# A change to a kernel

A Trainium2 kernel in raw Bass for eight cores. Each change is traced through the code before it is run; then its result is given, and at the end why.

## The inputs

From the reference program:

~~~python
D_MODEL = 2048
BATCH = 4
SEQ = 2048
DEPTH = 1
DEC_BATCH = 128
DEC_SEQ = 8
D_MIX = D_MODEL
GDN_DK = 128
GDN_DV = 128
GDN_HEADS = (D_MIX // 2) // GDN_DV
GDN_QK = GDN_HEADS * GDN_DK
GDN_V = GDN_HEADS * GDN_DV
GDN_CONV_CH = 2 * GDN_QK + GDN_V
SSM_P = 64
SSM_N = 128
SSM_GROUPS = 2
SSM_DI = D_MIX - GDN_V
SSM_HEADS = SSM_DI // SSM_P
SSM_BC = SSM_GROUPS * SSM_N
SSM_CONV_CH = SSM_DI + 2 * SSM_BC
CONV_W = 4
CHUNK = 64
D_FF = -(-8 * D_MODEL // (3 * 256)) * 256
EPS = 1e-6
SPLITS = [GDN_CONV_CH, GDN_V, GDN_HEADS, GDN_HEADS, SSM_DI, SSM_CONV_CH, SSM_HEADS]
D_IN_PROJ = sum(SPLITS)
def setup_inputs(seed: int = 0) -> dict:
    key = jax.random.key(seed)
    ks = jax.random.split(key, 32)
    f32 = jnp.float32
    nrm = lambda k, shape, s: jax.random.normal(k, shape, f32) * s
    def inv_softplus_dt(k, n):
        dt = jnp.exp(jax.random.uniform(k, (DEPTH, n), f32, float(np.log(1e-3)), float(np.log(1e-1))))
        return dt + jnp.log(-jnp.expm1(-dt))
    return {
        'x_prompt': nrm(ks[0], (BATCH, SEQ, D_MODEL), 1.0),
        'x_sample': nrm(ks[1], (DEC_BATCH, DEC_SEQ, D_MODEL), 1.0),
        'state_gdn_conv': nrm(ks[2], (DEPTH, DEC_BATCH, CONV_W - 1, GDN_CONV_CH), 1.0),
        'state_gdn': nrm(ks[3], (DEPTH, DEC_BATCH, GDN_HEADS, GDN_DK, GDN_DV), 0.05),
        'state_ssm_conv': nrm(ks[4], (DEPTH, DEC_BATCH, CONV_W - 1, SSM_CONV_CH), 1.0),
        'state_ssm': nrm(ks[5], (DEPTH, DEC_BATCH, SSM_HEADS, SSM_P, SSM_N), 0.1),
        'attn_norm_w': 1.0 + nrm(ks[6], (DEPTH, D_MODEL), 0.02),
        'w_in': nrm(ks[7], (DEPTH, D_MODEL, D_IN_PROJ), D_MODEL ** -0.5),
        'gdn_conv_w': nrm(ks[8], (DEPTH, CONV_W, GDN_CONV_CH), 0.5),
        'gdn_A_log': jnp.log(jax.random.uniform(ks[9], (DEPTH, GDN_HEADS), f32, 1.0, 16.0)),
        'gdn_dt_bias': inv_softplus_dt(ks[10], GDN_HEADS),
        'gdn_norm_w': 1.0 + nrm(ks[11], (DEPTH, GDN_DV), 0.02),
        'ssm_conv_w': nrm(ks[12], (DEPTH, CONV_W, SSM_CONV_CH), 0.5),
        'ssm_conv_b': nrm(ks[13], (DEPTH, SSM_CONV_CH), 0.02),
        'ssm_A_log': jnp.log(jax.random.uniform(ks[14], (DEPTH, SSM_HEADS), f32, 1.0, 16.0)),
        'ssm_dt_bias': inv_softplus_dt(ks[15], SSM_HEADS),
        'ssm_D': 1.0 + nrm(ks[16], (DEPTH, SSM_HEADS), 0.1),
        'ssm_norm_w': 1.0 + nrm(ks[17], (DEPTH, SSM_DI), 0.02),
        'w_out': nrm(ks[18], (DEPTH, D_MIX, D_MODEL), D_MIX ** -0.5),
        'ffn_norm_w': 1.0 + nrm(ks[19], (DEPTH, D_MODEL), 0.02),
        'w_gate': nrm(ks[20], (DEPTH, D_MODEL, D_FF), D_MODEL ** -0.5),
        'w_up': nrm(ks[21], (DEPTH, D_MODEL, D_FF), D_MODEL ** -0.5),
        'w_down': nrm(ks[22], (DEPTH, D_FF, D_MODEL), D_FF ** -0.5),
        'final_norm_w': 1.0 + nrm(ks[23], (D_MODEL,), 0.02),
    }
~~~

## The kernel

This version passes the check below. Parts that the changes do not touch are left out, as marked.

~~~python
import numpy as np
import concourse.bass as bass
import concourse.mybir as mybir
from contextlib import ExitStack
from concourse.bass_utils import run_bass_kernel_spmd
F32 = mybir.dt.float32
BF16 = mybir.dt.bfloat16
ALU = mybir.AluOpType
AF = mybir.ActivationFunctionType
AX = mybir.AxisListType
D = 2048
DIN = 6688
# ... lines 13 to 15 left out
EPSV = 1e-6
HW_ = 4 + NT
CHE = [(1024, 344), (1368, 344), (1712, 336)]
CHP = [(0, 344), (344, 344), (688, 336)] + CHE
TCH = [(0, 512), (512, 512), (1024, 128)]
NFB = 4
UNITS = [('g', h) for h in range(8)] + [('b', 0), ('s', 0, 0), ('s', 0, 1), ('b', 1), ('s', 1, 0), ('s', 1, 1)]
NU = len(UNITS)
LEVELS = (16, 32, 64)
def unit_blocks(u):
    un = UNITS[u]
    if un[0] == 'g':
        return [(8 + un[1], 'K', True), (16 + un[1], 'V', True), (un[1], 'Q', False)]
    if un[0] == 'b':
        return [(32 + un[1], 'K', True), (34 + un[1], 'Q', False)]
    b = 24 + 4 * un[1] + 2 * un[2]
    return [(b, 'K', True), (b + 1, 'V', True)]
def unit_gates(u):
    un = UNITS[u]
    if un[0] == 'g':
        return [un[1]]
    if un[0] == 'b':
        return []
    b = 8 + 4 * un[1] + 2 * un[2]
    return [b, b + 1]
def chunks(u, j):
    return CHP if unit_blocks(u)[j][2] else CHE
WORD = []
for _u in range(NU):
# ... lines 45 to 50 stand in the diff
    def add(self, eng, step, us, rank, after=(), ring=None, until=None, table=None):
        assert (eng, step) not in self.nodes, (eng, step)
        self.nodes[eng, step] = (us, rank, after, ring, until, table)
    def lists(self):
        nodes, done, free, table = self.nodes, {}, {}, None
        held = {r: [] for r in self.rings}
        left = {k: 0 for k in nodes}
        users = {}
        for k, (us, rank, after, ring, until, tab) in nodes.items():
            for d in after:
# ... lines 61 to 66 stand in the diff
        def begin(k):
            t = 0.0
            for d in nodes[k][2]:
                t = max(t, done[d[:2]] + (d[2] if len(d) > 2 else 0.0) + (HOP if d[0] != k[0] else 0.0))
            return t
        for k in ready:
            at[k] = begin(k)
        while ready:
            best = None
            for k in ready:
                us, rank, after, ring, until, tab = nodes[k]
                t = max(at[k], free.get(k[0], 0.0))
                if ring:
                    h = held[ring]
                    if len(h) >= self.rings[ring]:
                        e = h[-self.rings[ring]]
                        if e not in done:
                            continue
# ... lines 85 to 91 stand in the diff
            _, k, t = best
            us, rank, after, ring, until, tab = nodes[k]
            if ring:
                held[ring].append(until)
            if tab:
                table = tab
            done[k] = t + us
            free[k[0]] = t + us
            out[k[0]].append(k[1])
            ready.remove(k)
            for n in users.get(k, []):
                left[n] -= 1
                if left[n] == 0:
                    at[n] = begin(n)
                    ready.append(n)
        assert len(done) == len(nodes), [k for k in nodes if k not in done][:20]
        self.end = done
        return out
def period(u, a):
    return 100.0 * (2 * u + a)
FMN = {}
for _u in range(NU):
    for _j in range(len(unit_blocks(_u))):
        FMN[_u, _j] = len(FMN)
FMO = {n: uj for uj, n in FMN.items()}
# ... lines 117 to 123 left out
def before(u, j):
    kind = unit_blocks(u)[j][1]
    for v in range(u - 2, -1, -2):
        for i, x in enumerate(unit_blocks(v)):
            if x[1] == kind:
                return v, i
    return None
def s_before(u):
    return u - 1 if UNITS[u - 1][0] == 's' else u - 2
P, A, V, S, L = 'pe', 'act', 'dve', 'sp', 'pool'
def plan_dense(p, u):
    un = UNITS[u]
    nb = len(unit_blocks(u))
    for j in range(nb):
        k, n = WNUM['fm', u, j], FMN[u, j]
        nc_ = len(chunks(u, j))
        for c in range(nc_):
            r = period(u - 1, 1 if un[0] == 'g' and j == 2 else 0) + 60 + j
            if u == 0:
                r = -500.0 + c
            for q in range(4):
                w = [(L, ('w', k), 9.0)] if c == 0 and q == 0 else []
                if q:
                    w.append((P, ('fm', u, j, c, q - 1)))
                elif c:
                    w.append((P, ('fm', u, j, c - 1, 3)))
                if c == 0 and q == 0 and before(u, j):
                    w.append((P, done_with(*before(u, j))))
                if u == 0 and q == 0:
# ... lines 153 to 158 stand in the diff
                w.append((A, ('tap', u, j, c - 1, 0)))
            us = 0.62
            if c == nc_ - 1:
                us = 0.8
                if n >= 3:
                    w.append((P, ('ft', *FMO[n - 3])))
            p.add(A, ('tap', u, j, c, 0), us, r, w)
            for i in (1, 2, 3):
                p.add(V, ('tap', u, j, c, i), 0.58, r, [((A if i == 1 else V), ('tap', u, j, c, i - 1))])
        r = period(u - 1, 1 if un[0] == 'g' and j == 2 else 0) + 61 + j
        p.add(S, ('hst', n), 0.1, r, [(P, ('fs', *FMO[n - 2]))] if n >= 2 else [])
# ... lines 170 to 175 stand in the diff
            w.append((V, ('fs', *FMO[n - 2])))
        if n >= 4:
            w.append((S, ('spill', FMO[n - 4][0]), 2.0))
        p.add(A, ('fs', u, j), 1.2, r, w)
        p.add(V, ('fs', u, j), 1.1, r, [(A, ('fs', u, j))])
        p.add(P, ('ft', u, j), 0.15, r, [(A, ('fs', u, j)), (A, ('tap', u, j, nc_ - 1, 0))], 'D', (A, ('ft', u, j)))
        w = [(P, ('ft', u, j))]
        if n >= 2:
            w.append((S, ('ft', *FMO[n - 2]), 2.0))
        p.add(A, ('ft', u, j), 0.3, r, w)
        p.add(S, ('ft', u, j), 0.2, r, [(A, ('ft', u, j))])
        for a in (0, 1) if unit_blocks(u)[j][2] else (1,):
            w = [(V, ('tap', u, j, nc_ - 1 if a else 2, 3))]
            p.add(A, ('silu', u, j, a), 1.05, period(u, a) - 70 + j, w, table='silu')
    r = period(u - 1, 1 if un[0] == 'g' else 0) + 65
    for k in range(len(unit_gates(u))):
        kw, zi = WNUM['z', u, k], unit_gates(u)[k]
        for q in range(3):
            for i in range(4 if q < 2 else 1):
                w = []
                if i:
                    w = [(P, ('z', u, k, q, i - 1))]
                elif q:
                    w = [(P, ('z', u, k, q - 1, 3))]
                else:
                    w = [(L, ('w', kw), 9.0)]
                if u == 0 and i == 0:
                    w += [(A, ('nT', 16, 0)), (V, ('nT', 16, 1))]
                if i == 0 and q < 2:
                    if u == 0:
                        w.append((V, ('sums',)))
                    if u >= 9:
                        w.append((V, ('gend',)))
                    if u >= 12:
                        w.append((A, ('ym', 10, 15)))
                    if u in (2, 3, 4, 5, 6, 7):
                        w.append((V, ('f5', u - 2, 3)))
                if q == 2 and zi >= 2:
                    w.append((S, ('spill', [x for x in range(u) if zi - 2 in unit_gates(x)][0]), 2.0))
                p.add(P, ('z', u, k, q, i), 0.9, r, w, 'D' if i == 0 else None, (V, ('zc', u, k, q)))
# ... lines 216 to 219 left out
    p.add(S, ('spill', u), 0.1 * len(w), period(u, 1) - 50, [(A, ('sils', u))])
def plan_weights(p):
    for k, (kind, u, j) in enumerate(WORD):
# ... lines 223 to 225 left out
        if k >= 3:
            kind_, u_, j_ = WORD[k - 3]
            w.append((P, ('fs', u_, j_) if kind_ == 'fm' else ('z', u_, j_, 2, 0)))
        p.add(L, ('w', k), 1.2, 0.0, w)
def plan_gdn(p, u):
    last = u == 7
    for a in (0, 1):
        r = period(u, a) - 60
        for tg in (2 * a, 2 * a + 1):
# ... lines 235 to 252 left out
        for tg in (2 * a, 2 * a + 1):
# ... lines 254 to 261 left out
            p.add(P, ('gram', u, tg), 0.9, r + 1, w, 'R', (V, ('nt', u, tg)))
            w = [(P, ('gram', u, tg)), (A, ('dt', u, tg))]
# ... lines 264 to 283 left out
        for tg in (2 * a, 2 * a + 1):
# ... lines 285 to 310 left out
        for tg in (2 * a, 2 * a + 1):
# ... lines 312 to 388 left out
        for tg in range(4):
# ... lines 390 to 395 left out
        for tg in (2, 3):
# ... lines 397 to 467 left out
        p.add(A, ('y', u, t), 0.5, r + 3, [(V, ('yz', u, t))])
    p.add(P, ('hend', u), 0.25, r + 5, [(V, ('hu', u, 15))] + ([(S, ('hend', v), 2.0)] if v else []), 'R', (A, ('hend', u)))
    p.add(A, ('hend', u), 0.4, r + 5, [(P, ('hend', u))])
    p.add(S, ('hend', u), 0.1, r + 5, [(A, ('hend', u))])
    if un[2] == 1:
        p.add(V, ('yr', u), 0.2, r + 6, [(A, ('y', u, 15)), (A, ('y', u - 1, 15))] + ([(A, ('ym', 10, 15))] if u == 13 else []))
        p.add(A, ('yr', u), 0.6, r + 6, [(V, ('yr', u))], table='exp')
        for t in range(8, 16):
            w = [(A, ('yr', u))]
            if t > 8:
                w.append((P, ('ym', u, t - 1)))
            elif u == 13:
                w.append((P, ('ym', 10, 15)))
            p.add(A, ('ym', u, t), 1.0, r + 6, w)
            w = [(A, ('ym', u, t))]
            if t >= 10:
                w.append((S, ('ym', u, t - 2), 2.0))
            elif u == 13:
                w.append((S, ('ym', 10, t + 6), 2.0))
            p.add(P, ('ym', u, t), 0.45, r + 6, w, 'R', (V, ('ym', u, t)))
            p.add(V, ('ym', u, t), 0.7, r + 6, [(P, ('ym', u, t))])
            p.add(S, ('ym', u, t), 0.1, r + 6, [(V, ('ym', u, t))])
def plan_start(p):
# ... lines 491 to 496 stand in the diff
        for kq in (0, 1):
            p.add(P, ('nT', t, kq), 0.5, r, [(V, ('norm', t))] + ([(P, ('nT', t, 0))] if kq else []), 'R', ((A, V)[kq], ('nT', t, kq)))
            p.add((A, V)[kq], ('nT', t, kq), 1.1, r, [(P, ('nT', t, kq))])
# ... lines 500 to 506 stand in the diff
    p.add(P, ('cum',), 0.8, r, [(V, ('ga',))], 'R', (V, ('cum',)))
    p.add(P, ('rest',), 0.8, r, [(V, ('ga',))], 'R', (V, ('rest',)))
    p.add(P, ('tot',), 0.8, r, [(V, ('ga',))], 'R', (A, ('tot',)))
    p.add(P, ('sums',), 1.0, r, [(V, ('ga',))], 'R', (V, ('sums',)))
    p.add(A, ('eg0',), 0.6, r, [(P, ('cum',))], table='exp')
    p.add(A, ('tot',), 0.6, r, [(P, ('tot',))], table='exp')
    p.add(A, ('egls',), 0.9, r, [(P, ('sums',))], table='exp')
    p.add(V, ('cum',), 1.2, r, [(P, ('cum',)), (A, ('eg0',))])
    p.add(V, ('rest',), 0.8, r, [(P, ('rest',)), (A, ('sc1',))])
    p.add(V, ('sums',), 1.8, r, [(P, ('sums',)), (A, ('egls',)), (V, ('cum',)), (V, ('rest',))])
    p.add(P, ('rows',), 0.6, r, [(V, ('sums',))], 'R', (A, ('rows',)))
    p.add(A, ('rows',), 0.6, r, [(P, ('rows',))])
    p.add(A, ('xwc',), 0.5, r, [(V, ('sums',))], table='exp')
    p.add(S, ('grow',), 0.4, r, [(A, ('rows',)), (A, ('xwc',))])
DEND = [(P, ('z', 13, k, 2, 0)) for k in (0, 1)] + [(P, ('fs', 13, j)) for j in (0, 1)]
DFREE = [(V, ('zc', 13, k, q)) for k in (0, 1) for q in range(3)] + [(A, ('ft', 13, j)) for j in (0, 1)]
def plan_sample_gdn(p):
    r = period(13, 1) + 30
    p.add(S, ('sin',), 0.6, r, DEND + [(S, ('spill', 7), 2.0)])
    for h in range(8):
        w = [(S, ('stl', h - 1), 5.0)] if h else [(S, ('sin',))]
        if h >= 3:
            w.append((S, ('sts', h - 3), 6.0))
# ... lines 530 to 602 left out
def plan_sample_ssm(p):
    r = period(13, 1) + 60
    p.add(S, ('sbcl',), 0.1, r, DEND + [(S, ('spill', 13), 2.0)])
    p.add(S, ('x2',), 0.2, r + 50, [(S, ('spill', 13), 3.0), (S, ('ft', 13, 0), 3.0), (S, ('ft', 13, 1), 3.0), (V, ('fs', 13, 1))])
    send = [(V, ('ym', 13, 15)), (S, ('ym', 13, 15), 2.0), (S, ('hend', 13), 2.0)]
    p.add(S, ('ssl',), 0.4, r, send + [(S, ('spill', 13), 2.0)])
# ... lines 609 to 698 left out
    def at(self, *event):
        if self.known is None:
            return self.sem('pe_step'), 1
        name, value = self.known[event]
        return self.sem(name), value
# ... lines 704 to 709 left out
        before, self.held[k] = self.held[k], what
        self.where[what] = self.banks[k]
        return self.banks[k], before
    def of(self, *what):
        return self.where[what]
def v3(ap, a):
    return ap.rearrange("p (a b) -> p a b", a=a)
def build(known):
# ... lines 718 to 764 left out
    def rows_of(d, t0, n):
        return bass.AP(d.tensor, t0 * PITCH, [[128, 128], [PITCH, n], [1, 128]])
    def diag_of(d, n, t0=0):
        return bass.AP(d.tensor, t0 * PITCH, [[2064, n], [128, 16], [1, 16]])
# ... lines 769 to 775 left out
    PB_ = [es.enter_context(nc.psum_tensor("pb%d" % i, [128, 512], F32)) for i in range(8)]
    C = Counts(nc, es, known)
    PSD = Ring([b[:, :] for b in PB_[0:3]])
    PSR = Ring([b[:, :] for b in PB_[3:6]])
    PSU = Ring([PB_[0][:, :], PB_[2][:, :]])
    GOB = PB_[1][:, :]
    SC, OB = PB_[6][:, :], PB_[7][:, :]
# ... lines 783 to 868 left out
    AB3 = v3(M.take("ab", 17 * 32), 17)
# ... lines 870 to 982 left out
    def buf(u, j):
        b, kind, full = unit_blocks(u)[j]
        return CVB[kind, u % 2]
    def tok(u, j, t):
        b, kind, full = unit_blocks(u)[j]
        o = t if full else t - 8
        return buf(u, j)[:, o * 128:(o + 1) * 128]
    def cflat(u, j):
        return CW3[:, unit_blocks(u)[j][0], :]
# ... lines 992 to 1004 left out
    def pe_prog(pe):
        def bank(ring, *what):
            b, held = ring.take(*what)
            if held is not None:
                pe.wait_ge(*C.at(*held))
            return b
        def put(ins, *what):
            ins.then_inc(C.inc('pe_step', 'ps', *what))
        def tr4(what, srcs):
            b = bank(PSR, *what)
# ... lines 1015 to 1017 left out
        def mm4(what, lh, rh):
            b = bank(PSR, *what)
# ... lines 1020 to 1022 left out
        def setup():
            pe.wait_ge(*C.at('setup_rows'))
            pe.wait_ge(*C.at('ident'))
            b = bank(PSR, 'cw')
# ... lines 1027 to 1029 left out
            b = bank(PSR, 'nw')
# ... lines 1031 to 1033 left out
        def nT(t, kq):
            pe.wait_ge(*C.at('xn', t))
            pe.wait_ge(*C.at('idb'))
            b = bank(PSR, 'hT', t, kq).bitcast(BF16)
            for i in range(8):
                k = kq * 8 + i
                ins = pe.transpose(tl(b, i), tl(XNB[t % 2], k), IDB)
            put(ins, 'hT', t, kq)
        def fm(u, j, c, q):
            k = WNUM['fm', u, j]
            W3 = v3(WB[k % 3], 16)
            t0, n = chunks(u, j)[c]
            if q == 0:
                if c == 0:
                    pe.wait_ge(*C.at('w', k))
                if u == 0:
                    last = -(-(t0 + n) // 128) - 1
# ... lines 1051 to 1053 left out
                b = bank(PSD, 'fm', u, j, c)
            else:
                b = PSD.of('fm', u, j, c)
            for kc in range(4 * q, 4 * q + 4):
                ins = pe.matmul(b[:, 0:n + 4], W3[:, kc, :], hT3[:, kc, t0:t0 + n + 4], start=(kc == 0), stop=(kc == 15))
            if q == 3:
                put(ins, 'fm', u, j, c)
        def fs(u, j):
            n = FMN[u, j]
            W3 = v3(WB[WNUM['fm', u, j] % 3], 16)
            if u == 0 and j == 0:
                pe.wait_ge(*C.at('hT', 16, 0))
                pe.wait_ge(*C.at('hT', 16, 1))
            b = bank(PSD, 'fs', u, j)
            for kc in range(16):
                pe.matmul(b[:, 0:128], W3[:, kc, :], hT3[:, kc, 4 + 2048:4 + NT], start=(kc == 0), stop=(kc == 15))
            pe.wait_ge(*C.at('hst', n))
            put(pe.transpose(b[:, 128:176], HSTB[n % 2][0:48, :], ID[0:48, 0:48]), 'fs', u, j)
        def ft(u, j):
            n = FMN[u, j]
            b = bank(PSD, 'cst', n)
            pe.wait_ge(*C.at('lstp', n))
            pe.wait_ge(*C.at('fs', u, j))
            put(pe.transpose(b[0:51, 0:128], LST[n % 3][:, 0:51], ID), 'cst', n)
        def z(u, k, q, i):
            kw = WNUM['z', u, k]
            W3 = v3(WB[kw % 3], 16)
            if i == 0:
                if q == 0:
                    pe.wait_ge(*C.at('w', kw))
                b = bank(PSD, 'z', u, k, q)
            else:
                b = PSD.of('z', u, k, q)
            t = 8 + 4 * q + i
            for kc in range(16):
                ins = pe.matmul(tl(b, i), hT3[:, kc, 4 + t * 128:4 + (t + 1) * 128], W3[:, kc, :],
# ... lines 1090 to 1100 stand in the diff
                    ins = pe.matmul(b[:, i * 32:(i + 1) * 32], hT3[:, kc, 4 + t * 128:4 + (t + 1) * 128], WAB3[:, kc, :],
# ... lines 1102 to 1110 stand in the diff
            put(pe.matmul(bank(PSR, 'cum')[:, 0:384], UI['p'], GA[:, 0:384], start=True, stop=True), 'cum')
        def rest():
            pe.wait_ge(*C.at('ga'))
            put(pe.matmul(bank(PSR, 'rest')[:, 0:384], MS['p'], GA[:, 0:384], start=True, stop=True), 'rest')
        def tot():
            pe.wait_ge(*C.at('ga'))
            put(pe.matmul(bank(PSR, 'tot')[:, 0:384], ONES, GA[:, 0:384], start=True, stop=True), 'tot')
        def sums():
            pe.wait_ge(*C.at('ga'))
            pe.wait_ge(*C.at('rhe'))
            b = bank(PSR, 'sums')
            pe.matmul(b[:, 384:408], UI['s'], GA[:, 384:408], start=True, stop=True)
            pe.matmul(b[:, 408:432], MS['s'], GA[:, 384:408], start=True, stop=True)
            put(pe.matmul(b[:, 0:384], ONES, RHE, start=True, stop=True), 'sums')
        def rows():
            pe.wait_ge(*C.at('gct'))
            b = bank(PSR, 'rows')
            for i in range(3):
                pe.transpose(tl(b, i), tl(GCT, i), ID)
            put(pe.transpose(b[0:24, 384:512], G17[:, 384:408], ID), 'rows')
        def kt(u, tg):
            pe.wait_ge(*C.at('cv', u, 0, tg // 2))
            tr4(('kt', u, tg), [tok(u, 0, 4 * tg + i) for i in range(4)])
        def vt(u, tg):
# ... lines 1135 to 1139 left out
        def gram(u, tg):
            pe.wait_ge(*C.at('cv', u, 0, tg // 2))
            ks_ = [tok(u, 0, 4 * tg + i) for i in range(4)]
            mm4(('gram', u, tg), ks_, ks_)
# ... lines 1144 to 1147 left out
        def lv(u, tg, b, what):
# ... lines 1149 to 1152 left out
            if what == 'W':
                if b == 16:
                    pe.wait_ge(*C.at('rb', u, tg))
                    pe.wait_ge(*C.at('gram', u, tg))
# ... lines 1157 to 1171 left out
        def ks(u, t):
# ... lines 1173 to 1177 left out
            put(pe.matmul(SC[:, 0:128], tok(u, 0, t), SB[t % 2] if t else ZERO, start=True, stop=True), 'ks', u, t)
        def x(u, t):
            pe.wait_ge(*C.at('ks', u, t))
            pe.wait_ge(*C.at('lv', u, t // 4, 64, 'P'))
            put(pe.matmul(SC[:, 128:256], tl(PBM, t), RHS[t % 2], start=True, stop=True), 'x', u, t)
        def up(u, t):
# ... lines 1184 to 1187 left out
            put(pe.matmul(SC[:, 256:384], tl(KTM, t), XK[t % 2], start=True, stop=True), 'upd', u, t)
# ... lines 1189 to 1216 left out
        def y(u, t):
            p, i = t // 2, t % 2
            yb = (SC, OB)[i]
# ... lines 1220 to 1236 left out
        def hu(u, t):
# ... lines 1238 to 1240 left out
            b = bank(PSR, 'hu', u, t)
            put(pe.matmul(b[:, 0:256], tl(BTM, t), tl(XW[(t // 2) % 2], t % 2, 256), start=True, stop=True), 'hu', u, t)
        def hend(u):
            pe.wait_ge(*C.at('H', u, 15))
            b = bank(PSR, 'hend', u)
# ... lines 1246 to 1266 left out
        def sks(h, i):
            st3 = v3(ST[h % 3], 16)
            if i == 0:
                pe.wait_ge(*C.at('st_in', h))
                pe.wait_ge(*C.at('sqd', h // 4))
                b = bank(PSR, 'sks', h)
# ... lines 1273 to 1278 left out
        def sktok(h):
            b = bank(PSR, 'sk_tok', h)
            pe.wait_ge(*C.at('sks', h))
            put(pe.transpose(tl(b, 0), tl(KQT[h % 2], 0), ID), 'sk_tok', h)
        def sx(h):
            b = bank(PSR, 'sx', h)
# ... lines 1285 to 1299 left out
        def su(h, s4):
            b = bank(PSU, 'su', h, s4)
# ... lines 1302 to 1307 left out
        def sbt():
            pe.wait_ge(*C.at('sbc_in'))
            b = bank(PSR, 'sbt')
            pe.transpose(tl(b, 0), tl(SBC, 0), ID)
            put(pe.transpose(tl(b, 1), tl(SBC, 1), ID), 'sbt')
        def scb():
            pe.wait_ge(*C.at('sbc_in'))
            b = bank(PSR, 'scb')
# ... lines 1316 to 1321 left out
        def alp():
            pe.wait_ge(*C.at('sae'))
            b = bank(PSR, 'alp')
# ... lines 1325 to 1331 left out
        def syo(b_, s4):
            g = b_ // 4
            ht = v3(HTS[s4 % 2], 4)
            ob = tl((SC, OB)[b_ % 2], b_ // 2)
# ... lines 1336 to 1343 left out
        def shu(b_, s4):
            g = b_ // 4
            b = bank(PSU, 'shu', b_, s4)
# ... lines 1347 to 1349 left out
        def syt(g):
            b = bank(PSR, 'syt', g)
# ... lines 1352 to 1368 left out
        steps = dict(nT=nT, fm=fm, fs=fs, ft=ft, z=z, ab0=ab0, ab1=ab1, cum=cum, rest=rest, tot=tot, sums=sums, rows=rows,
                     kt=kt, vt=vt, qt=qt, gram=gram, qk=qk, lv=lv, ks=ks, x=x, up=up, o=o, tr=tr, bt=bt, cbt=cbt, xt=xt,
# ... lines 1371 to 1382 left out
        for dq in range(4):
            pe.wait_ge(*C.at('wo', dq))
            for ot in range(9):
                b = bank(PS8, 'out', ot, dq)
# ... lines 1387 to 1392 left out
        for ot in range(9):
            pe.wait_ge(*C.at('xn2', ot))
            for kq in range(4):
                b = bank(PS8, 'h2T', ot, kq)
                for j in range(4):
                    ins = pe.transpose(tl(b, j), tl(XN2, kq * 4 + j), ID)
                put(ins, 'h2T', ot, kq)
        pe.wait_ge(*C.at('h2T', 8, 3))
        for gi, (b0, nb) in enumerate(GROUPS):
            wd3 = v3(WD[gi % 2], NFB)
            for j in range(nb):
# ... lines 1404 to 1407 left out
                for ci, (t0, n) in enumerate(TCH):
                    b = bank(PS8, 'gate', fb, ci)
                    for kc in range(16):
                        ins = pe.matmul(b[:, 0:n], wg[:, kc, :], H2T3[:, kc, t0:t0 + n], start=(kc == 0), stop=(kc == 15))
                    put(ins, 'gate', fb, ci)
                    b = bank(PS8, 'up_', fb, ci)
                    for kc in range(16):
                        ins = pe.matmul(b[:, 0:n], wu[:, kc, :], H2T3[:, kc, t0:t0 + n], start=(kc == 0), stop=(kc == 15))
# ... lines 1416 to 1418 left out
            for ot in range(9):
                for dq in range(4):
                    b = bank(PS8, 'down', gi, ot, dq)
# ... lines 1422 to 1425 left out
    def act_prog(act):
# ... lines 1427 to 1435 left out
        def setup():
            act.wait_ge(*C.at('small_in'))
            done(act.activation(NA, NA, AF.Exp), 'na_exp')
            for i in (0, 1):
                half = slice(64 * i, 64 * i + 64)
                done(act.copy(SDC[half, :], SDR[half, :].rearrange("p (j a) -> p a j", a=2)[:, i, :]), 'sdc', i)
# ... lines 1442 to 1447 left out
        def norm(t):
# ... lines 1449 to 1457 left out
        def nT(t, kq):
            act.wait_ge(*C.at('ps', 'hT', t, 0))
            done(act.copy(hT3[:, 0:8, 4 + t * 128:4 + (t + 1) * 128], v3(PSR.of('hT', t, 0).bitcast(BF16), 8)), 'hT', t, 0)
        def tap(u, j, c, i):
            t0, n = chunks(u, j)[c]
            ps, cw = PSD.of('fm', u, j, c), cflat(u, j)
            b, kind, full = unit_blocks(u)[j]
            o = t0 if full else t0 - 1024
            act.wait_ge(*C.at('ps', 'fm', u, j, c))
# ... lines 1467 to 1472 left out
            done(act.activation(buf(u, j)[:, o:o + n], ps[:, 1:1 + n], AF.Identity, scale=cw[:, 0:1], bias=cw[:, 4:5]),
                 'tap', u, j, c, 0)
            if c == len(chunks(u, j)) - 1:
# ... lines 1476 to 1495 left out
        def ft(u, j):
# ... lines 1497 to 1501 left out
        def sc1():
            act.wait_ge(*C.at('ab'))
            done(act.activation(AB3[:, :, 0:8], AB3[:, :, 0:8], AF.Exp, scale=-1.0), 'e_b')
            act.wait_ge(*C.at('ab_dt'))
            done(act.activation(AB3[:, :, 8:32], AB3[:, :, 8:32], AF.Exp), 'e_a')
            act.wait_ge(*C.at('e_b'))
            act.wait_ge(*C.at('e_a'))
            done(act.activation(SP3, AB3, AF.Ln, bias=1.0), 'sp')
            act.wait_ge(*C.at('sp'))
            done(act.activation(LND3, SP3[:, :, 16:32], AF.Ln), 'lnd')
            done(act.copy(LNB3, SP3[:, :, 0:8]), 'lnb')
        def eg0():
            act.wait_ge(*C.at('ps', 'cum'))
            done(act.activation(EG3[:, 0:16, :], v3(PSR.of('cum')[:, 0:384], 16), AF.Exp), 'eg0')
        def tot():
            act.wait_ge(*C.at('ps', 'tot'))
            done(act.activation(EGL3, v3(PSR.of('tot')[:, 0:384], 16), AF.Exp), 'tot')
        def egls():
            act.wait_ge(*C.at('ps', 'sums'))
            done(act.activation(EG3[:, 16, :], PSR.of('sums')[:, 384:408], AF.Exp), 'eg1')
            done(act.activation(EGLS3, v3(PSR.of('sums')[:, 0:384], 16), AF.Exp), 'egls')
        def rows():
            act.wait_ge(*C.at('ps', 'rows'))
            done(act.copy(GROW, PSR.of('rows')), 'rows')
        def xwc():
            act.wait_ge(*C.at('xwt'))
            done(act.activation(XWC3, XWT3, AF.Exp), 'xwc')
        def gend():
            act.wait_ge(*C.at('mix_out', 7, 3))
            act.wait_ge(*C.at('mix_out', 7, 2))
            act.wait_ge(*C.at('gst_p', 7))
            act.wait_ge(*C.at('fin', 7, 3))
            act.wait_ge(*C.at('ps', 'tr', 7, 3))
        def silu(u, j, a):
            full = unit_blocks(u)[j][2]
            act.wait_ge(*C.at('fm', u, j, len(chunks(u, j)) - 1 if a else 2))
            b = buf(u, j)[:, 1024 * a:1024 * a + 1024] if full else buf(u, j)
            done(act.activation(b, b, AF.Silu), 'cv', u, j, a)
        def silz(u, k):
            un = UNITS[u]
            act.wait_ge(*C.at('z', u, k, 0))
            act.wait_ge(*C.at('z', u, k, 1))
            zt = ZG[u % 2] if un[0] == 'g' else v3(ZS[un[2]], 8)[:, :, k * 128:(k + 1) * 128]
            done(act.activation(zt, zt, AF.Silu), 'zg', u, k)
        def sils(u):
            for j in range(len(unit_blocks(u))):
                n = FMN[u, j]
                act.wait_ge(*C.at('stap', n, 3))
                done(act.activation(SCV[n % 4], SCV[n % 4], AF.Silu), 'scv', n)
            for k, zi in enumerate(unit_gates(u)):
                act.wait_ge(*C.at('z', u, k, 2))
                done(act.activation(ZSB[zi % 2], ZSB[zi % 2], AF.Silu), 'zsm', zi)
        def squares(what, src, acc, i0, *event):
            act.wait_ge(*C.at('ps', *what))
            for i in range(4):
                square(tl(src, i), acc[:, i0 + i:i0 + i + 1], i, 1, 'sq', *event, i)
        def ktq(u, tg, i):
            ps = PSR.of('kt', u, tg)
            act.wait_ge(*C.at('ps', 'kt', u, tg))
            for k in (2 * i, 2 * i + 1):
                t = 4 * tg + k
                if u > 0 and k == 0:
                    act.wait_ge(*C.at('lnk', u - 1, tg // 2))
# ... lines 1565 to 1611 left out
        def x(u, t):
# ... lines 1613 to 1616 left out
            ps = SC[:, 128:256]
# ... lines 1618 to 1728 left out
        def kqt(h):
# ... lines 1730 to 1732 left out
            kq = PSR.of('sks', h)[:, 0:256].rearrange("p (s a t) -> p a s t", s=16, a=2)
            done(act.copy(KQT[h % 2].rearrange("p (a s t) -> p a s t", a=2, s=16), kq), 'sks', h)
# ... lines 1735 to 1782 left out
        def syo(b):
# ... lines 1784 to 1786 left out
            done(act.copy(tl(YOT, b), tl((SC, OB)[b % 2], b // 2)), 'syo', b)
# ... lines 1788 to 1801 left out
        steps = dict(norm=norm, nT=nT, tap=tap, fs=fs, ft=ft, sc1=sc1, eg0=eg0, tot=tot, egls=egls, rows=rows, xwc=xwc,
# ... lines 1803 to 1820 left out
        for fb in range(44):
            for ci, (t0, n) in enumerate(TCH):
# ... lines 1823 to 1839 left out
    def dve_prog(dve):
# ... lines 1841 to 1846 left out
        def bank_copy(out, src, *what):
            dve.wait_ge(*C.at('ps', *what))
            done(dve.tensor_copy(out, src), *what)
# ... lines 1850 to 1854 left out
        def norm(t):
# ... lines 1856 to 1859 left out
        def nT(t, kq):
# ... lines 1861 to 1863 left out
        def tap(u, j, c, i):
            t0, n = chunks(u, j)[c]
            ps, cw = PSD.of('fm', u, j, c), cflat(u, j)
            o = t0 if unit_blocks(u)[j][2] else t0 - 1024
            dst = buf(u, j)[:, o:o + n]
            if c == len(chunks(u, j)) - 1:
                dve.wait_ge(*C.at('lstp', FMN[u, j]))
            dve.wait_ge(*C.at('tap', u, j, c, i - 1))
            stt(dst, ps[:, 1 + i:1 + i + n], cw[:, i:i + 1], dst, ALU.mult, ALU.add,
                *(('fm', u, j, c) if i == 3 else ('tap', u, j, c, i)))
# ... lines 1874 to 1879 left out
        def zc(u, k, q):
            un = UNITS[u]
            src = PSD.of('z', u, k, q)
            if q == 2:
                zi = unit_gates(u)[k]
                if zi >= 2:
                    dve.wait_ge(*C.at('zsd_out', zi - 2))
                bank_copy(ZSB[zi % 2], src[:, 0:128], 'z', u, k, q)
                return
            if un[0] == 'g':
                if u == 0:
                    dve.wait_ge(*C.at('ps', 'sums'))
                dst = v3(ZG[u % 2], 8)[:, 4 * q:4 * q + 4, :]
            else:
                if u >= 12:
                    dve.wait_ge(*C.at('ymc', 10, 15))
                dst = v3(ZS[un[2]], 8)[:, 4 * q:4 * q + 4, k * 128:(k + 1) * 128]
            bank_copy(dst, v3(src, 4), 'z', u, k, q)
        def gend():
            dve.wait_ge(*C.at('ps', 'tr', 7, 3))
            dve.wait_ge(*C.at('mix_out', 7, 2))
            dve.wait_ge(*C.at('mix_out', 7, 3))
            dve.wait_ge(*C.at('gst_p', 7))
        def ab():
# ... lines 1904 to 1910 stand in the diff
            tt(AB3[:, :, 8:32], AB3[:, :, 8:32], DTB.unsqueeze(1).to_broadcast([128, 17, 24]), ALU.add, 'ab_dt')
        def ga():
            dve.wait_ge(*C.at('consts'))
            dve.wait_ge(*C.at('sp'))
            tt(GA3, SP3[:, :, 8:32], NA.unsqueeze(1).to_broadcast([128, 17, 24]), ALU.mult, 'ga')
            dve.wait_ge(*C.at('ga'))
            tt(RHE3, GA3[:, 16, :].unsqueeze(1).to_broadcast([128, 16, 24]), RM.unsqueeze(2).to_broadcast([128, 16, 24]),
               ALU.mult, 'rhe')
            done(dve.tensor_copy(GAS, GA3[:, 16, :]), 'gas')
        def cum():
            dve.wait_ge(*C.at('ps', 'cum'))
            c = v3(PSR.of('cum')[:, 0:384], 16)
            dve.wait_ge(*C.at('eg0'))
            done(dve.tensor_copy(G3[:, 0:16, :], c), 'g0')
            done(dve.tensor_copy(GCT.rearrange("p (c t) -> p t c", c=24), c), 'cum')
        def rest():
            dve.wait_ge(*C.at('ps', 'rest'))
            r = v3(PSR.of('rest')[:, 0:384], 16)
            done(dve.tensor_copy(REST3[:, 0:16, :], r[:, :, 0:8]), 'rest0')
            dve.wait_ge(*C.at('lnd'))
            tt(XWT3[:, 0:16, :], r[:, :, 8:24], LND3[:, 0:16, :], ALU.add, 'rest')
        def sums():
            dve.wait_ge(*C.at('ps', 'sums'))
            dve.wait_ge(*C.at('egls'))
            s_ = PSR.of('sums')
            done(dve.tensor_copy(G3[:, 16, :], s_[:, 384:408]), 'gct')
            done(dve.tensor_copy(REST3[:, 16, :], s_[:, 408:416]), 'rest1')
            tt(XWT3[:, 16, :], s_[:, 416:432], LND3[:, 16, :], ALU.add, 'xwt')
            done(dve.tensor_scalar(NEG3, EG3[:, :, 0:8], -1.0, None, ALU.mult), 'sums')
            dve.wait_ge(*C.at('g0'))
            dve.wait_ge(*C.at('gct'))
            tt(BIASS3, LND3, G3[:, :, 8:24], ALU.subtract, 'biass')
        def lnk(u, a):
            h, c = UNITS[u][1], slice(8 * a, 8 * a + 8)
            dve.wait_ge(*C.at('lnk', u, a))
            tt(T1K[:, c], LNK[:, c], LNB3[:, c, h], ALU.add, 't1k', u, a)
            dve.wait_ge(*C.at('t1k', u, a))
            stt(BIASJ[:, c], T1K[:, c], -1.0, G3[:, c, h], ALU.mult, ALU.subtract, 'biasj', u, a)
            if u > 0:
                dve.wait_ge(*C.at('kd', u - 1, a))
            tt(KDT[:, c], REST3[:, c, h], T1K[:, c], ALU.subtract, 'kdp', u, a)
        def dte(u, tg):
            dve.wait_ge(*C.at('gbc', u, tg))
            dve.wait_ge(*C.at('biasj', u, tg // 2))
            for i in range(4):
                t = 4 * tg + i
                stt(tl(DT[tg % 2], i), tl(GBC[tg % 2], i), BIASJ[:, t:t + 1], MASKT['p'], ALU.add, ALU.add,
                    *(('dte', u, tg) if i == 3 else ('dte_', u, t)))
        def nt(u, tg):
            dve.wait_ge(*C.at('ps', 'gram', u, tg))
            dve.wait_ge(*C.at('dt', u, tg))
            if u > 0:
                dve.wait_ge(*C.at('ps', 'lv', u - 1, tg, 64, 'W'))
            tt(tl(NTM, tg, 512), PSR.of('gram', u, tg), DT[tg % 2], ALU.mult, 'gram', u, tg)
        def qk(u, tg):
            dve.wait_ge(*C.at('ps', 'qk', u, tg))
            if u > 0:
                dve.wait_ge(*C.at('ps', 'o', u - 1, 4 * tg + 3))
            dve.wait_ge(*C.at('dt', u, tg))
            tt(tl(QKM, tg - 2, 512), PSR.of('qk', u, tg), DT[tg % 2], ALU.mult, 'qk', u, tg)
            dve.wait_ge(*C.at('ps', 'qt', u, tg))
            dve.wait_ge(*C.at('egb', u, tg))
            q = tl(buf(u, 2), tg - 2, 512)
            tt(q, q, GBC[tg % 2], ALU.mult, 'qd', u, tg)
        def inverse4(un, rr, tmp, n, *key):
            u_, r_, x_ = un[0:n, :], rr[0:n, :], tmp[0:n, :]
            dve.wait_ge(*C.at('u_in', *key))
            done(dve.tensor_scalar(u_, u_, -1.0, None, ALU.mult), 'u_neg', *key)
            done(dve.tensor_copy(r_, I16[0:n, :]), 'row0', *key)
            dve.wait_ge(*C.at('u_neg', *key))
            dve.wait_ge(*C.at('row0', *key))
            done(dve.tensor_copy(part(r_, 16, (68, 4), (1, 1)), part(u_, 1, (68, 4), (1, 1))), 'row1', *key)
            dve.wait_ge(*C.at('row1', *key))
            for i in (2, 3):
                tt(part(x_, 0, (16, 4), (4, i), (1, i)), part(u_, i, (68, 4), (0, i), (16, i)),
                   part(r_, 0, (68, 4), (1, i), (16, i)), ALU.mult, 'rowx%d' % i, *key)
                dve.wait_ge(*C.at('rowx%d' % i, *key))
                done(dve.tensor_reduce(part(r_, 16 * i, (68, 4), (1, i)), part(x_, 0, (16, 4), (4, i), (1, i)), AX.X, ALU.add),
                     'row%d' % i, *key)
                dve.wait_ge(*C.at('row%d' % i, *key))
        def inverse8(un, rr, rt, tmp, n, m, *key):
            u_, r_, t_, x_ = un[0:n, :], rr[0:n, :], rt[0:n, :], tmp[0:n, :]
            dve.wait_ge(*C.at('row3', *key))
            e, o = 17 * 8 * m, 17 * (8 * m + 4)
            x4 = part(x_, 64 * m, (16, 4), (4, 4), (1, 4))
            tt(x4, part(u_, e + 4, (1, 4), (0, 4), (16, 4)), part(r_, e, (0, 4), (1, 4), (16, 4)), ALU.mult, 'b8x', m, *key)
            dve.wait_ge(*C.at('b8x', m, *key))
            done(dve.tensor_reduce(part(t_, 16 * m, (4, 4), (1, 4)), x4, AX.X, ALU.add), 'b8t', m, *key)
            dve.wait_ge(*C.at('b8t', m, *key))
            tt(x4, part(r_, o, (16, 4), (0, 4), (1, 4)), part(t_, 16 * m, (0, 4), (1, 4), (4, 4)), ALU.mult, 'b8y', m, *key)
            dve.wait_ge(*C.at('b8y', m, *key))
            done(dve.tensor_reduce(part(r_, o - 4, (16, 4), (1, 4)), x4, AX.X, ALU.add), 'b8r', m, *key)
        def inverse16(un, rr, rt, tmp, n, i, *key):
# ... lines 2004 to 2006 left out
            if i < 2:
                if i == 0:
                    dve.wait_ge(*C.at('b8r', 0, *key))
                    dve.wait_ge(*C.at('b8r', 1, *key))
                else:
                    dve.wait_ge(*C.at('ct', 0, *key))
                tt(x4, part(u_, 8 + 4 * m, (1, 4), (0, 8), (16, 8)), part(r_, 0, (0, 4), (1, 8), (16, 8)), ALU.mult, 'cx', m, *key)
                dve.wait_ge(*C.at('cx', m, *key))
                done(dve.tensor_reduce(part(t_, 32 * m, (8, 4), (1, 8)), x4, AX.X, ALU.add), 'ct', m, *key)
            else:
                dve.wait_ge(*C.at(*(('row_', *key) if m else ('ct', 1, *key))))
                tt(x4, part(r_, 17 * 8 + 64 * m, (16, 4), (0, 8), (1, 8)), part(t_, 0, (0, 4), (1, 8), (8, 8)), ALU.mult,
                   'cy', m, *key)
                dve.wait_ge(*C.at('cy', m, *key))
                done(dve.tensor_reduce(part(r_, 128 + 64 * m, (16, 4), (1, 8)), x4, AX.X, ALU.add),
                     *(('row', *key) if m else ('row_', *key)))
                if m:
                    dve.wait_ge(*C.at('row', *key))
                    done(dve.tensor_copy(v3(t_, 16), part(r_, 0, (1, 16), (16, 16))), 'rt', *key)
# ... lines 2026 to 2052 left out
        def ks(u, t):
# ... lines 2054 to 2060 left out
            stt(RHS[t % 2], SC[:, 0:128], NEG3[:, t, h:h + 1], tok(u, 1, t), ALU.mult, ALU.add, 'ks', u, t)
        def up(u, t):
# ... lines 2063 to 2073 left out
            stt(new, SB[t % 2] if t else ZERO, EGL3[:, t, h:h + 1], SC[:, 256:384], ALU.mult, ALU.add,
# ... lines 2075 to 2077 left out
                done(dve.tensor_scalar(new, new, FLAG, None, ALU.mult), 'S', u, t)
# ... lines 2079 to 2106 left out
        def cbt(u, tg):
            bank_copy(tl(CBT, tg - 2, 512), PSR.of('cbt', u, tg), 'cbt', u, tg)
# ... lines 2109 to 2140 left out
        def y(u, t):
            hf, c, yt = UNITS[u][2], heads(u), YT[t % 2]
            yb = (SC, OB)[t % 2]
# ... lines 2144 to 2269 left out
        def scb():
            bank_copy(SCB, PSR.of('scb')[:, 0:256], 'scb')
# ... lines 2272 to 2311 left out
        steps = dict(norm=norm, nT=nT, tap=tap, fs=fs, zc=zc, gend=gend, ab=ab, ga=ga, cum=cum, rest=rest, sums=sums, lnk=lnk,
# ... lines 2313 to 2330 left out
        for ot in range(9):
# ... lines 2332 to 2337 left out
            for kq in range(4):
                dve.wait_ge(*C.at('ps', 'h2T', ot, kq))
                tt(H2T3[:, kq * 4:kq * 4 + 4, ot * 128:(ot + 1) * 128], v3(PS8.of('h2T', ot, kq), 4),
                   FNW[:, kq * 4:kq * 4 + 4].unsqueeze(2).to_broadcast([128, 4, 128]), ALU.mult, 'h2T', ot, kq)
        for gi, (b0, nb) in enumerate(GROUPS):
            for j in range(nb):
                fb = b0 + j
                for ci, (t0, n) in enumerate(TCH):
# ... lines 2346 to 2350 left out
                    tt(FFT3[:, j, t0:t0 + n], SIL[c % 2][:, 0:n], PS8.of('up_', fb, ci)[:, 0:n], ALU.mult, 'up_', fb, ci)
# ... lines 2352 to 2367 left out
    def pool_prog(pool):
# ... lines 2369 to 2381 left out
        def weights(k):
            kind, u, j = WORD[k]
            if k >= 3:
                kind_, u_, j_ = WORD[k - 3]
                pool.wait_ge(*C.at('ps', *(('fs', u_, j_) if kind_ == 'fm' else ('z', u_, j_, 2))))
            if kind == 'fm':
                cb = unit_blocks(u)[j][0]
# ... lines 2389 to 2473 left out
    def sp_prog(sp):
# ... lines 2475 to 2496 left out
        def hst(n):
            cb = unit_blocks(FMO[n][0])[FMO[n][1]][0]
            src = st_gconv[:, cb * 128:(cb + 1) * 128] if cb < 24 else st_sconv[:, (cb - 24) * 128:(cb - 23) * 128]
            if n >= 2:
                sp.wait_ge(*C.at('ps', 'fs', *FMO[n - 2]))
            dma(HSTB[n % 2][0:48, :], src, 'hst%d' % (n % 2), 'hst', n)
        def norm(t):
# ... lines 2504 to 2506 left out
        def ft(u, j):
            n = FMN[u, j]
            cb = unit_blocks(u)[j][0]
# ... lines 2510 to 2518 left out
        def spill(u):
            for j in range(len(unit_blocks(u))):
                n = FMN[u, j]
                sp.wait_ge(*C.at('scv', n))
                dma(SCVd[unit_blocks(u)[j][0]], SCV[n % 4], 'scv%d' % (n % 4), 'scv_out', n)
# ... lines 2524 to 2536 left out
        def nto(u, tg):
            sp.wait_ge(*C.at('gram', u, tg))
# ... lines 2539 to 2695 left out
        steps = dict(norm=norm, hst=hst, ft=ft, grow=grow, spill=spill, gbc=gbc, nto=nto, ub=ub, rpo=rpo, rbl=rbl, pbl=pbl,
# ... lines 2697 to 2756 left out
        m.update(xin=xin, flag=np.full((128, 1), float(r), np.float32),
                 st_gconv=np.ascontiguousarray(sgc[16 * c:16 * c + 16].reshape(48, 3072)),
                 st_g=np.ascontiguousarray(sg[16 * c:16 * c + 16]),
                 st_sconv=np.ascontiguousarray(ssc[16 * c:16 * c + 16].reshape(48, 1536)),
                 st_s=np.ascontiguousarray(ssm[16 * c:16 * c + 16]))
        in_maps.append(m)
    res = run_bass_kernel_spmd(nc, in_maps, core_ids=list(range(8)))
    R = res.results
# ... lines 2765 to 2789 left out
~~~

## The check

Each version is built for the chip and then run in the instruction-level simulator with its race detector on. The run must end, and the outputs must be finite and agree with the reference within bounds. A version can fail by a data race, a semaphore race, a deadlock, NaN or inf, wrong values, a read of memory that it has not written, or a refusal by the build. The simulator fills memory that was never written with NaN and refuses most reads of bytes that still belong to an earlier tile.

## Change 1, to the kernel above

~~~diff
--- before.py
+++ after.py
@@ -45,6 +45,7 @@
     WORD += [('fm', _u, _j) for _j in range(len(unit_blocks(_u)))] + [('z', _u, _k) for _k in range(len(unit_gates(_u)))]
 WNUM = {x: i for i, x in enumerate(WORD)}
 HOP = 0.2
+TIE, FLOOR = 0.1, 300.0
 class Plan:
     def __init__(self, rings):
         self.nodes, self.order, self.rings = {}, [], rings
@@ -61,6 +62,20 @@
                 assert d[:2] in nodes, (k, d)
                 left[k] += 1
                 users.setdefault(d[:2], []).append(k)
+        tail, wait = {}, {k: len(users.get(k, [])) for k in nodes}
+        todo = [k for k in nodes if wait[k] == 0]
+        for k in todo:
+            tail[k] = nodes[k][0]
+            for n in users.get(k, []):
+                for d in nodes[n][2]:
+                    if d[:2] == k:
+                        lag = (d[2] if len(d) > 2 else 0.0) + (HOP if d[0] != n[0] else 0.0)
+                        tail[k] = max(tail[k], nodes[k][0] + lag + tail[n])
+            for d in nodes[k][2]:
+                wait[d[:2]] -= 1
+                if wait[d[:2]] == 0:
+                    todo.append(d[:2])
+        first = {k: TIE * nodes[k][1] - max(tail[k], FLOOR) for k in nodes}
         ready = [k for k in nodes if left[k] == 0]
         at = {}
         out = {e: [] for e in ('pe', 'act', 'dve', 'pool', 'sp')}
@@ -85,7 +100,7 @@
                         t = max(t, done[e] + HOP)
                 if tab and tab != table:
                     t += 1.3
-                key = (int(t * 10.0), rank, t)
+                key = (int(t * 10.0), first[k], t)
                 if best is None or key < best[0]:
                     best = (key, k, t)
             assert best, ready[:20]
@@ -153,6 +168,8 @@
                     t0, n_ = chunks(u, j)[c]
                     last = -(-(t0 + n_) // 128) - 1
                     w += [(A, ('nT', last, 0)), (V, ('nT', last, 1))]
+                if c == nc_ - 1 and q == 0 and n >= 3:
+                    w.append((P, ('ft', *FMO[n - 3])))
                 p.add(P, ('fm', u, j, c, q), 0.6, r, w, 'D' if q == 0 else None, (V, ('tap', u, j, c, 3)))
             w = [(P, ('fm', u, j, c, 3))]
             if c:
@@ -170,6 +187,8 @@
         w = [(P, ('fm', u, j, nc_ - 1, 3)), (S, ('hst', n), 3.0)]
         if u == 0:
             w += [(A, ('nT', 16, 0)), (V, ('nT', 16, 1))]
+        if n >= 4:
+            w.append((S, ('spill', FMO[n - 4][0]), 2.0))
         p.add(P, ('fs', u, j), 1.1, r, w, 'D', (A, ('fs', u, j)))
         w = [(P, ('fs', u, j)), (A, ('tap', u, j, nc_ - 1, 0))]
         if n >= 2:
@@ -491,6 +510,8 @@
     for t in range(17):
         r = -1000.0 + t
         w = [(S, ('norm', t - 3), 6.0)] if t >= 3 else []
+        if t:
+            w.append((A, ('norm', t - 1)))
         p.add(A, ('norm', t), 2.9, r, w, table='exp')
         p.add(V, ('norm', t), 2.4, r, [(A, ('norm', t))] + ([(P, ('nT', t - 2, 1))] if t >= 2 else []))
         p.add(S, ('norm', t), 0.1, r, [(V, ('norm', t))])
@@ -500,7 +521,7 @@
     r = -900.0
     t16 = [(A, ('nT', 16, 0)), (V, ('nT', 16, 1))]
     p.add(P, ('ab0',), 7.0, r, t16, 'R', (V, ('ab',)))
-    p.add(P, ('ab1',), 0.5, r, [(P, ('ab0',))], 'R', (V, ('ab',)))
+    p.add(P, ('ab1',), 0.5, r, [(P, ('ab0',))])
     p.add(V, ('ab',), 1.2, r, [(P, ('ab1',))])
     p.add(A, ('sc1',), 2.5, r, [(V, ('ab',))], table='exp')
     p.add(V, ('ga',), 1.3, r, [(A, ('sc1',))])
@@ -1090,11 +1111,10 @@
                                 start=(kc == 0), stop=(kc == 15))
             if i == (3 if q < 2 else 0):
                 put(ins, 'z', u, k, q)
-        def ab(name, t0, n):
+        def ab(name, b, t0, n):
             pe.wait_ge(*C.at('wab'))
             pe.wait_ge(*C.at('hT', 16, 0))
             pe.wait_ge(*C.at('hT', 16, 1))
-            b = bank(PSR, name)
             for i in range(n):
                 t = t0 + i
                 for kc in range(16):
@@ -1102,9 +1122,9 @@
                                     start=(kc == 0), stop=(kc == 15))
             put(ins, name)
         def ab0():
-            ab('ab0', 0, 16)
+            ab('ab0', bank(PSR, 'ab0'), 0, 16)
         def ab1():
-            ab('ab1', 16, 1)
+            ab('ab1', SC, 16, 1)
         def cum():
             pe.wait_ge(*C.at('consts'))
             pe.wait_ge(*C.at('ga'))
@@ -1904,7 +1924,7 @@
             dve.wait_ge(*C.at('xn', 16))
             dve.wait_ge(*C.at('ps', 'hT', 16, 1))
             bank_copy(AB3[:, 0:16, :], v3(PSR.of('ab0'), 16), 'ab0')
-            bank_copy(AB3[:, 16, :], PSR.of('ab1')[:, 0:32], 'ab1')
+            bank_copy(AB3[:, 16, :], SC[:, 0:32], 'ab1')
             C.same(('ab',), ('ab1',))
             dve.wait_ge(*C.at('ab0'))
             dve.wait_ge(*C.at('ab1'))
~~~

### Trace

1. The hunks, in order.
   - `TIE, FLOOR = 0.1, 300.0`: two planner constants.
   - `lists()`: computes `tail` (longest path to the end) for each node, then `first`.
   - `key`: the tie value becomes `first[k]` instead of `rank`. Engine orders may change.
   - `plan_dense`, PE `fm`: the last chunk's q=0 gains an edge from `ft` of block n-3.
   - `plan_dense`, PE `fs`: gains an edge from `spill` of block n-4's unit.
   - `plan_start`, ACT `norm` t: gains an edge from `norm` t-1.
   - `plan_start`, `ab1`: no longer holds an R bank.
   - PE `ab`: takes its bank as an argument; `ab1` uses `SC` (bank pb6) instead of a PSR bank.
   - DVE `ab`: reads `SC[:, 0:32]`.

2. The tail pass. `wait[k]` starts at the number of user entries. A node enters `todo` when its count reaches 0, and every entry in `nodes[k][2]` takes one off its producer. `users` gets one entry per edge, duplicates included, so the counts agree. Appending to `todo` while iterating over it visits the new items. Each user's `tail[n]` exists before its producer is reached. Every node of an acyclic graph gets a tail, so `first` has no missing key.

3. Does a new edge close a cycle?
   - `fm` of block n waits for `ft` of n-3. For n=3, (1,0) at chunk 5, that is `ft(0,0)`, which hangs on block 0's `fs` and taps. All indices go down.
   - `fs` of block n waits for `spill` of block n-4's unit. A unit has at most three blocks, so that unit is earlier: n=4 is (1,1), n-4=0, and `spill(0)` needs unit 0 through `sils`. The ACT `fs` node already carried that edge.
   - `norm` t after t-1 runs one way.
   - No cycle appears in the printed edges.

4. What do the dense edges do to the rings? Formerly PE could take a D bank for a last chunk whose ACT tap needed `ft(n-3)`, and `ft` also needs a D bank. Three such holds would empty the ring. The new edge puts `ft(n-3)` before the bank is taken; the `fs` edge does the same for the spill. These are edges in the plan only; the instructions keep their waits.

5. Ring bookkeeping for `ab1`. The plan drops `'R'` for it, and the code drops `bank(PSR, name)` from `ab`, while `ab0` passes `bank(PSR, 'ab0')`. Plan and `Ring` both advance once for `ab0`, not at all for `ab1`. With three PSR banks, `cum` takes the next slot, and its wait is on whatever event held that slot. The `ab0` slot is released by event `ab0`, incremented by `bank_copy(..., 'ab0')`. That event survives.

6. Legality and data of `ab1`. Its loop has n=1, i=0, t=16: sixteen matmuls into `SC[:, 0:32]`, fp32, starting on kc==0 and stopping on kc==15, within one 2 KiB bank. `put(ins, 'ab1')` increments `pe_step` under `('ps','ab1')`; `bank_copy` waits on exactly that and then reads the same 32 columns into `AB3[:, 16, :]`, [128, 32] on both sides. The first matmul's start overwrites, so earlier PSUM contents do not matter.

7. Who else uses pb6? Among others, `ks`, `x` and `up` use columns 0:128, 128:256 and 256:384; `y` and `syo` use `(SC, OB)`. The close one is `ks(0,0)`. The PSUM page of the Trainium skill makes a PE write and a VectorE access in one bank a collision even at different columns. Can `ks(0,0)` write `SC` before DVE has copied `ab1`?
   - The copy is followed on DVE by waits for `ab0` and `ab1`, then `ab_dt`; ACT `sc1` waits on `ab` and `ab_dt`, DVE `ga` waits on `sp`, PE `cum` waits on `ga`. So any PE instruction after `cum` is ordered after the read.
   - `ks(0,0)` uses `tok(0,0,0)` and `ZERO`, and needs no gate value itself. Its K half could be ready after chunk 2 (tokens 688 to 1031, last tile 8), before tile 16. Its waits and plan edges are left out. If they hold only `cv`, PE could issue it near `ab1`.
   - `x(0,0)` is behind `lv ... 64 'P'`, which descends from `gram`, `dt`, `gbc` and `grow`, all after `sums`. Whether `ks(0,0)` is similarly held is undecided by the printed lines. The `ab0` chain has the longer tail, since it leads to NEG3 and the decay, so ties favour it; but the first key is start time, so the tie rule alone proves nothing.

8. Does the new order break implied order among `nT`? `ab` waits only for `hT` 16 yet reads tiles 0 to 15, and chunk c at u=0 names only its last tile. This rests on ACT and DVE copying tiles in ascending order. ACT `norm` is now chained; DVE `norm` t takes 2.4 us, so t=16 ends at least that long after 15. PE kept from `nT(15)` by higher-tail work that long could swap the pair. `nT(14,1)` feeds `norm` 16 directly, so its tail is long. For 15 and 16 a swap is possible by arithmetic; on PE it could come from more urgent `fm` work, which is limited to unit 0: weight slot 3 waits for `fs(0,0)`, itself behind tile 16.

9. Waits against plan elsewhere. DVE `ab` waits for `xn` 16 and `hT` 16; its plan path runs `ab1`, `ab0`, `nT` 16. DVE `cum` waits for `eg0`, planned. `sums` waits for `egls`, `g0`, `gct` and uses `lnd`, planned through `cum`, `rest`. `zc` at u=0 waits for `sums`' matmul; `z` is planned after DVE `sums`. `hst` n waits for `fs` n-2, planned. No printed wait points at a node a new order could place behind it.

10. PE interleaving. `fm` parts q=0..3 may now be split by other matmuls, but all four accumulate in their chunk's one PSD bank, found by `PSD.of`. The start clears one bank only, as the Trainium skill's PSUM page states, so another bank's partial sum stands.

11. Weighing. No fault follows from the printed lines. The riskiest new access is `ab1` in `SC` against `ks(0,0)`; the `ga` wait in `cum` closes it for any PE work after `cum`, and the unseen edges of `ks` decide the rest. If that order is missing, a bank race comes first. The forecast is a pass, with that doubt.

Verdict before the run: it passes the check (chance of passing: 66 in 100).

### Result

The version failed with a data race.

~~~text
RaceCondition: Single-core race (core 0)
READ(V0_93) without proper synchronization with prior op WRITE(V0_93) which is Activation instruction #103, but this READ is only synchronized with Activation instructions through #101.
Prior Instruction I-21020 : ACT Activation out=[dt.float32@V0_93_set+1024:[[2048, 128], [1, 1024]]] in=[dt.float32@V0_93_set+1024:[[2048, 128], [1, 1024]], 0, 1, 0] func=ActivationFunctionType.Silu  update:S[act_step]++1
Current Instruction I-25737 : DVE TensorScalarPtr out=[dt.float32@V0_93_set+1368:[[2048, 128], [1, 344]]] in=[dt.float32@pb2_set+3:[[512, 128], [1, 344]], dt.float32@cw_59_set+82:[[180, 128], [1, 1]], dt.float32@V0_93_set+1368:[[2048, 128], [1, 344]]] op0=AluOpType.mult reverse0=False op1=AluOpType.add reverse1=False apply_transpose=False is_tensor_scalar_addr=False is_scalar_tensor_tensor=True is_tensor_tensor_scan=False negate_second_output=False  update:S[dve_step]++1
~~~

## Trying a fix

The reader, DVE I-25737, runs tap i=2 (pb2 offset 3) of block 16 (cw offset 82 = 16*5+2) on `V0` columns 1368 to 1711: unit 0, j=1, chunk 4. The prior writer is ACT #103, Silu on 1024 to 2047; the tap is ordered only through #101. `silu` waits for tap 3 of chunk 5 alone, counting on chunk 4's taps being earlier on DVE. No plan edge says so. Chunk 4's last tap has no user, so the `first[k]` tie sinks it to `FLOOR`, while chunk 5's tail is long. The plan must chain chunks on DVE; that serves both `silu` halves. The `nT` copies, and the `ym` copies behind the wait for `ym` 15, carry the same unchained order.

~~~diff
--- before.py
+++ after.py
@@ -182,5 +182,8 @@
             p.add(A, ('tap', u, j, c, 0), us, r, w)
             for i in (1, 2, 3):
-                p.add(V, ('tap', u, j, c, i), 0.58, r, [((A if i == 1 else V), ('tap', u, j, c, i - 1))])
+                w = [((A if i == 1 else V), ('tap', u, j, c, i - 1))]
+                if i == 1 and c:
+                    w.append((V, ('tap', u, j, c - 1, 3)))
+                p.add(V, ('tap', u, j, c, i), 0.58, r, w)
         r = period(u - 1, 1 if un[0] == 'g' and j == 2 else 0) + 61 + j
         p.add(S, ('hst', n), 0.1, r, [(P, ('fs', *FMO[n - 2]))] if n >= 2 else [])
@@ -505,5 +508,5 @@
                 w.append((S, ('ym', 10, t + 6), 2.0))
             p.add(P, ('ym', u, t), 0.45, r + 6, w, 'R', (V, ('ym', u, t)))
-            p.add(V, ('ym', u, t), 0.7, r + 6, [(P, ('ym', u, t))])
+            p.add(V, ('ym', u, t), 0.7, r + 6, [(P, ('ym', u, t))] + ([(V, ('ym', u, t - 1))] if t > 8 else []))
             p.add(S, ('ym', u, t), 0.1, r + 6, [(V, ('ym', u, t))])
 def plan_start(p):
@@ -517,6 +520,14 @@
         p.add(S, ('norm', t), 0.1, r, [(V, ('norm', t))])
         for kq in (0, 1):
-            p.add(P, ('nT', t, kq), 0.5, r, [(V, ('norm', t))] + ([(P, ('nT', t, 0))] if kq else []), 'R', ((A, V)[kq], ('nT', t, kq)))
-            p.add((A, V)[kq], ('nT', t, kq), 1.1, r, [(P, ('nT', t, kq))])
+            w = [(V, ('norm', t))]
+            if kq:
+                w.append((P, ('nT', t, 0)))
+            elif t:
+                w.append((P, ('nT', t - 1, 1)))
+            p.add(P, ('nT', t, kq), 0.5, r, w, 'R', ((A, V)[kq], ('nT', t, kq)))
+            w = [(P, ('nT', t, kq))]
+            if t:
+                w.append(((A, V)[kq], ('nT', t - 1, kq)))
+            p.add((A, V)[kq], ('nT', t, kq), 1.1, r, w)
     r = -900.0
     t16 = [(A, ('nT', 16, 0)), (V, ('nT', 16, 1))]
~~~

With tap 1 of each chunk listed after tap 3 of the chunk before, the DVE count for chunk 5 covers chunk 4, and the count for chunk 2 covers chunks 0 and 1. The added edges run from lower to higher chunk or tile, so no cycle or ring hold arises from them. The order of all engines shifts, however, and unprinted steps may rest on rank order in the same way; such a race, or `ks` in `SC`, may show next. Chance of passing: 62 in 100.

The patched version failed with a data race.

~~~text
RaceCondition: Single-core race (core 0)
WRITE(dt1_148) without proper synchronization with prior op READ(dt1_148) which is DVE instruction #118, but this WRITE is only synchronized with DVE instructions through #112.
Prior Instruction I-25788 : DVE TensorTensor out=[dt.float32@ntm_142_set+512:[[2048, 128], [1, 512]]] in=[dt.float32@pb5_set:[[512, 128], [1, 512]], dt.float32@dt1_148_set:[[512, 128], [1, 512]]] op=AluOpType.mult  update:S[dve_step]++1
[cut]
~~~

### A second try, on top of the first

The first fault is gone; another that it hid now shows. The prior reader, DVE #118, is `nt` of unit 0, tg 1: it multiplies pb5 by `dt1` into `ntm` column 512. The later writer, covered only through DVE #112, is cut; likely it is the `dt` or `dte` of tg 3, which shares `DT[tg % 2]`. Printed `dte` waits for `gbc` and `biasj` only; nothing there names `nt` of tg-2. Whether the plan lacks that edge too is not printed. The plan and the code have to put each `dte` behind the `nt` two tiles back, also across units. The plan line is unprinted, so `Plan.add` supplies the edge; a `gram` chain keeps the R ring from filling in reverse.

~~~diff
--- before.py
+++ after.py
@@ -52,4 +52,10 @@
     def add(self, eng, step, us, rank, after=(), ring=None, until=None, table=None):
         assert (eng, step) not in self.nodes, (eng, step)
+        if eng == V and step[0] == 'dte':
+            u, tg = step[1:]
+            if tg > 1:
+                after = list(after) + [(V, ('nt', u, tg - 2))]
+            elif u:
+                after = list(after) + [(V, ('nt', u - 1, tg + 2))]
         self.nodes[eng, step] = (us, rank, after, ring, until, table)
     def lists(self):
@@ -282,4 +288,6 @@
             if u:
                 w.append((P, ('lv', u - 1, tg, 64, 'W')))
+            if tg:
+                w = list(w) + [(P, ('gram', u, tg - 1))]
             p.add(P, ('gram', u, tg), 0.9, r + 1, w, 'R', (V, ('nt', u, tg)))
             w = [(P, ('gram', u, tg)), (A, ('dt', u, tg))]
@@ -1984,4 +1992,8 @@
             dve.wait_ge(*C.at('gbc', u, tg))
             dve.wait_ge(*C.at('biasj', u, tg // 2))
+            if tg > 1:
+                dve.wait_ge(*C.at('gram', u, tg - 2))
+            elif u:
+                dve.wait_ge(*C.at('gram', u - 1, tg + 2))
             for i in range(4):
                 t = 4 * tg + i
~~~

A `dte` listed after the `nt` two tiles back, and waiting for its `gram` event, cannot overwrite `DT` early; the ACT exponent behind it inherits the higher DVE count. Risks: the plan's `dte` step may be named otherwise, and a PSR bank taken by `qk` ahead of `gram` could now close a ring hold. Further unprinted steps that leaned on rank order may race next, which weighs most. Chance of passing: 42 in 100.

The patched version passed the check.

The run confirms the patches together; the patched version was not run on a chip. The chunk edges cure the first fault, giving up free chunk order on DVE. They are not the only way that the plan "must" take: a `silu` that waits for the last tap of each chunk in its half, with matching plan edges, would order the same accesses. The writer of the second fault is cut from the message, so `dt` or `dte` of tg 3 is inferred. That the plan needed the edge is a guess at left-out lines: the wait alone may have sufficed. The `nT`, `ym` and `gram` chains were not tested alone. `qk` also reads `DT[tg % 2]`, and the next unit's `dte` names no `qk`; `gbc` may cover that.

## Why change 1 failed

The rule comes from the code: a wait on the last of several instructions covers the earlier ones only while the engine lists them earlier. `until` is no edge, so releasing a bank gave chunk 4 no tail. At unit 0 `r = -500.0 + c` protected the passing kernel: at equal start times, rank put chunk 4 first.

The second fault has its own rule. `DT` has two slots, so the `dte` that rewrites a slot must be ordered behind each reader of it, `nt` two tiles back included. The `gbc` and `biasj` waits are all that `dte` prints; any order with `nt` came through left-out lines or from the old list order. The message has `nt`'s read as the prior op, so the new list did not put `dte` first: it only took away a wait that had covered `nt`.

A chip could give wrong values in the first fault: the Trainium skill's PSUM page states VectorE's queue is FIFO, so the late taps of chunk 4 may be accumulated onto activated data.

The trace in hindsight. Step 9 is where it fell short: "No printed wait points at a node a new order could place behind it" asks whether a wait can be met, not whether it covers every producer and reader. It never visited ACT `silu`, whose wait names one chunk for a write over three, nor DVE `dte`, whose printed waits name no reader of the slot it rewrites. Comparing the printed users of chunk 4's and chunk 5's last taps would have shown the first risk; the full tail of chunk 5 runs through lines left out.

Step 8 asked the right question, but only of `nT`. Step 11's "No fault follows from the printed lines" is false: silu's printed wait and the printed tap edges give the first one.

Step 7 miscounts: chunk 2 is `(688, 336)`, so its tokens end at 1023 and its last tile is 7, not 1031 and 8. Its worry over `ks(0,0)` against `ab1` is no fault shown by any run: the patched version leaves `SC` for `ab1` and passes.

To carry over. When a planner's tie-break changes, list every wait that stands for several earlier instructions through the last of them, and check that a plan edge or a wait, not the old rank, keeps them in order; list also every write that reuses a slot, and check that a wait or an explicit drain, not list order alone, puts it behind each earlier compute reader.
